# A change to a kernel

A Trainium2 kernel in Tile. Each change is traced through the code before it is run; then its result is given, and at the end why.

## The inputs

From the reference program:

~~~python
D_MODEL = 1024
BATCH = 1
SEQ = 256
DEPTH = 1
MEM_LEN = 256
D_CONV = D_MODEL
CONV_KERNEL = 31
D_SHORT = D_MODEL
SHORT_KERNEL = 3
D_POOL = D_MODEL
POOL_WINDOWS = (2, 4, 8, 16)
N_POOL_GROUPS = 4
POOL_GROUP = D_POOL // N_POOL_GROUPS
N_BRANCHES = 3
D_IN_PROJ = 2 * D_CONV + 3 * D_SHORT + D_POOL + N_BRANCHES * D_MODEL
N_XHEADS = 4
XHEAD_DIM = D_MODEL // N_XHEADS
N_EXPERTS = 32
TOP_K = 4
D_EXPERT = D_MODEL
SWIGLU_LIMIT = 7.0
SWIGLU_ALPHA = 1.702
EXPERT_BLOCK = 128
DEEPNORM_ALPHA = float((2 * DEPTH) ** 0.25)
DEEPNORM_BETA = float((8 * DEPTH) ** -0.25)
LN_EPS = 1e-5
DEPTH_2 = 2
HEAD_DIM = 64
N_SB_HEADS = 8
N_MOBA_HEADS = 8
N_ATT_HEADS = N_SB_HEADS + N_MOBA_HEADS
ATT_W = N_ATT_HEADS * HEAD_DIM
SB_QBLOCK = 128
MOBA_BLOCK = 256
MOBA_TOPK = 3
MOBA_QBLOCK = 32
N_RET_HEADS = 4
RET_DK = D_MODEL // N_RET_HEADS
RET_DV = 2 * RET_DK
RET_QK_W = N_RET_HEADS * RET_DK
RET_V_W = N_RET_HEADS * RET_DV
RET_CHUNK = 128
D_FF = -(-8 * D_MODEL // 768) * 256
def setup_inputs(seed=0):
    out = dict(first_inputs(seed))
    for name, value in second_inputs(seed + 1).items():
        if name != "x":
            out[name + "_2"] = value
    return out
def setup_inputs(seed=0):
    import zlib
    import numpy as np
    out = dict(_drawn_inputs(seed))
    spreads = {}
    factors = {'mem_ln_g': 4.962,
     'mem_ln_b': 2.891,
     'ln_a_b': 4.214,
     'b_a_out': 3.791,
     'b_gu': 8.0,
     'b_down': 8.0,
     'ret_gn_2': 2.883}
    for name, (base, spread) in spreads.items():
        noise = np.random.default_rng([zlib.crc32(name.encode()), seed]).standard_normal(out[name].shape)
        drawn = base * np.exp(spread * noise) if base else spread * noise
        out[name] = __import__('jax').numpy.asarray(drawn.astype(out[name].dtype))
    for name, factor in factors.items():
        out[name] = (out[name] * factor).astype(out[name].dtype)
    return out
~~~

## The kernel

This version passes the check below. Parts that the changes do not touch are left out, as marked.

~~~python
import math
from collections import deque
from contextlib import ExitStack
import numpy as np
import concourse.bass as bass
import concourse.tile as tile
from concourse import mybir
from concourse._compat import with_exitstack
F32 = mybir.dt.float32
F32R = mybir.dt.float32r
I32 = mybir.dt.int32
AF = mybir.ActivationFunctionType
# ... lines 13 to 15 left out
D = 1024
T = 256
NCH = 8
NE = 32
CAP = 64
DFF = 2816
NFF = DFF // 128
# ... lines 23 to 30 left out
HB = 3
# ... lines 32 to 37 left out
AHD = (0, 0, 0, 2)
# ... lines 39 to 70 left out
def _slices(w, cols):
    b = w[:, cols]
    return [b[k * 128:(k + 1) * 128] for k in range(b.shape[0] // 128)]
# ... lines 74 to 79 left out
def _blk(j):
    return slice(j * 256, (j + 1) * 256)
# ... lines 82 to 89 left out
def host_layout(inp):
    A = {k: np.asarray(v) for k, v in inp.items()}
# ... lines 92 to 97 left out
    for n, w in VECS:
# ... lines 99 to 101 left out
        elif n == "conv_b_w":
# ... lines 103 to 109 left out
    def wi(s, j):
        return _slices(win, slice(sec[s] * 1024 + j * 256, sec[s] * 1024 + j * 256 + 256))
# ... lines 112 to 118 left out
    for g in range(4):
        sl += _slices(A["pool_w"][0, g], slice(0, 256))
# ... lines 121 to 129 left out
    r["wpre"], _ = _pack(sl)
# ... lines 131 to 140 left out
    for rows in ((slice(512, 1024), slice(0, 512)) if FIRST else (slice(0, 512), slice(512, 1024))):
# ... lines 142 to 159 left out
    for rows in (slice(0, 1536), slice(1536, 2048)):
# ... lines 161 to 163 left out
    r["wpost"], _ = _pack(sl)
# ... lines 165 to 176 left out
    ci = np.empty((4, 16), np.float32)
    for g, w in enumerate((2, 4, 8, 16)):
        ci[g] = 1.0 / np.minimum(np.arange(16) + 1, w)
    cst.append(np.broadcast_to(ci.reshape(1, 64), (128, 64)))
    r["cst"] = np.ascontiguousarray(np.concatenate(cst, axis=1).astype(np.float32))
    pos = np.arange(T, dtype=np.float32)
    k = np.arange(128)
    q = np.arange(128)
    def tables(dim, rows):
        inv = (np.float32(10000.0) ** (-np.arange(0, dim, 2, dtype=np.float32) / np.float32(dim))).astype(np.float32)
        ang = (pos[:, None] * inv[None, :]).astype(np.float32)
        c, s = np.cos(ang).T, np.sin(ang).T
        rep = rows // c.shape[0]
        return np.tile(c, (rep, 1)), np.tile(s, (rep, 1))
    cm, sm = tables(64, 128)
    cr, sr = tables(256, 128)
    caus = np.where(k[:, None] >= q[None, :], 0.0, NEG)
    strict = (k[:, None] < q[None, :])
    parts = [cm, sm, caus, 0.0 * caus, caus, strict, later]
    r["cst2"] = np.ascontiguousarray(np.concatenate([p.astype(np.float32) for p in parts], axis=1))
    r["cst3"] = np.ascontiguousarray(np.concatenate([cr, sr], axis=1).astype(np.float32))
    parts = []
    for h in range(4):
        lg = np.log1p(-(2.0 ** (-5.0 - h)))
        d = q[None, :] - k[:, None]
        d0 = np.where(d >= 0, np.exp(lg * np.maximum(d, 0)), 0.0)
        d1 = np.exp(lg * (d + 128))
        parts += [d0 / 16.0, d1 / 16.0]
    r["dec"] = np.ascontiguousarray(np.concatenate([p.astype(np.float32) for p in parts], axis=1))
    return {n: np.ascontiguousarray(v) for n, v in r.items()}
INS = ["xT", "memT", "cols", "wpre", "wadb", "cb", "wpost", "rw", "rb", "wgu", "wdn", "bgu", "bdn", "cst", "cst2", "cst3", "cst4", "dec"]
class Weights:
    GR = 4
    def __init__(self, B, dram, share):
        self.B, self.dram, self.share = B, dram, share
        self.i = self.j = 0
        self.ready = deque()
        self.ins = ()
        self.raw = {}
        self.cur = None
        self.place = {}
        self.aside = 0
    def load(self, g, parts=None):
        if parts is None and (g in self.raw or g >= self.dram.shape[0]):
            return
        if g not in self.raw:
            self.raw[g] = self.B.raw.tile([128, 16, 256], F32, tag="raw", name="wraw")
        n = 4 if g == 0 else 1
        for i in parts or range(n):
            w = slice(16 * i // n, 16 * (i + 1) // n)
            self.B.nc.sync.dma_start(self.raw[g][:, w], self.dram[g][:, w])
    def split(self, eng=None):
        g, s = divmod(self.j, 16)
        self.load(g)
        nc = self.B.nc
        src = self.raw[g][:, s:s + self.GR, :]
        if self.aside and self.j // self.GR in self.aside:
            eng = nc.gpsimd
        if self.j in self.place:
            wh, wl = self.place.pop(self.j)
        else:
            wh = self.B.wp.tile([128, self.GR, 256], F32R, tag="wh", name="wh")
            wl = self.B.wp.tile([128, self.GR, 256], F32R, tag="wl", name="wl")
        self.ins = (nc.scalar.activation(wh, src, AF.Copy).ins,
                    (eng or nc.vector).tensor_tensor(wl, src, wh.bitcast(F32), op=ALU.subtract).ins)
        self.ready.append((wh, wl))
        self.j += self.GR
        if s + self.GR == 16:
            del self.raw[g]
    def prefetch(self, n, eng=None):
        while self.j < self.i + n * self.GR:
            self.split(eng)
    def next(self):
        k = self.i % self.GR
        if k == 0:
            if self.i == self.j:
                self.split()
            self.cur = self.ready.popleft()
        self.i += 1
# ... lines 256 to 261 stand in the diff
    B = Block()
    B.nc = nc
    B.tc = tc
    V, S, G, PE = nc.vector, nc.scalar, nc.gpsimd, nc.tensor
    cp = ctx.enter_context(tc.tile_pool(name="cp", bufs=1))
    B.raw = ctx.enter_context(tc.tile_pool(name="raw", bufs=RB))
    tp = ctx.enter_context(tc.tile_pool(name="tp", bufs=TP))
    ps = ctx.enter_context(tc.tile_pool(name="ps", bufs=4, space=PSUM))
    def tmp(shape=(128, 256), tag="t", dt=F32, bufs=None):
        return tp.tile(list(shape), dt, tag=tag, name="tmp_" + tag, bufs=bufs)
    def psum(shape, tag="mm", bufs=None):
        return ps.tile(list(shape), F32, tag=tag, name="ps_" + tag, bufs=bufs)
    X0 = cp.tile([128, NCH, T], F32, name="X0")
    cols = cp.tile([128, NCOL], F32, name="cols")
    cst = cp.tile([128, A["cst"].shape[1]], F32, name="cst")
    ones = cp.tile([128, 128], F32, name="ones")
    mean = cp.tile([128, 128], F32, name="mean")
    eps5 = cp.tile([128, 1], F32, name="eps5")
    eps6 = cp.tile([128, 1], F32, name="eps6")
    G.memset(eps5, 1e-5)
    G.memset(ones, 1.0)
    G.memset(mean, 1.0 / D)
    G.memset(eps6, 1e-6)
    o = 0
    def part(w):
        nonlocal o
        o += w
        return cst[:, o - w:o]
    ident, cinv = part(128), part(64)
    def col(name, c, w=1):
        return cols[:, COL[name] + c:COL[name] + c + w]
    S.activation(tmp((128, 1), tag="junk", bufs=2), eps5, AF.Sigmoid)
    wst = Weights(B, A["wpre"], 0)
    for h in range(2):
        nc.sync.dma_start(X0[:, 4 * h:4 * h + 4], A["xT"][:, 4 * h:4 * h + 4])
        wst.load(0, (range(1), range(1, 4))[h])
    nc.sync.dma_start(cols, A["cols"])
    bg = deque()
    def paced():
        es = ExitStack()
        for i in (*wst.ins, *also):
            es.enter_context(tc.issue_after(i))
        return es
    also = []
    def pump(n):
        if not bg:
            return
        with paced() if pace[0] else ExitStack():
            for _ in range(min(n, len(bg))):
                bg.popleft()()
    pace = [True]
    spare = [lambda: None]
    class Part:
        def __init__(self, st, XH, XL, width):
            self.st, self.XH, self.XL, self.width = st, XH, XL, width
            self.pts = [psum([128, width]) for _ in range(2)]
            self.k = 0
        def run(self, n):
            for k in range(self.k, self.k + n):
                wh, wl = self.st.next()
                for m in range(2):
                    w = slice(m * 128, m * 128 + 128)
                    PE.matmul(self.pts[m], wh[:, w], self.XH[:, k, :self.width], start=(k == 0), stop=False)
# ... lines 325 to 330 stand in the diff
        n = len(kcs)
        with ExitStack() as es:
            for i, kc in enumerate(kcs):
                wh, wl = st.next()
                if i in mid:
                    es.enter_context(tc.issue_after(mid[i]()))
                for m in range(2):
                    w = slice(m * 128, m * 128 + 128)
                    PE.matmul(pts[m], wh[:, w], XH[:, kc, :width], start=(i == 0), stop=False)
                    PE.matmul(pts[m], wh[:, w], XL[:, kc, :width], start=False, stop=False)
                    PE.matmul(pts[m], wl[:, w], XH[:, kc, :width], start=False, stop=(i == n - 1))
                if i % 4 == 3:
                    pump(taps // 2)
        if ahead:
            st.prefetch(ahead)
        def out():
            for m in range(2):
                evac(m, pts[m])
        if rest is None:
            out()
        else:
            rest.append(out)
        pump(taps % 2)
    def product_tok(st, XH, XL, kcs, evac, taps=0):
        spare[0]()
        pts = [psum([128, 256]) for _ in range(2)]
        n = len(kcs)
        for i, kc in enumerate(kcs):
            wh, wl = st.next()
            for t in range(2):
                x = slice(t * 128, t * 128 + 128)
                PE.matmul(pts[t], XH[:, kc, x], wh, start=(i == 0), stop=False)
                PE.matmul(pts[t], XH[:, kc, x], wl, start=False, stop=False)
                PE.matmul(pts[t], XL[:, kc, x], wh, start=False, stop=(i == n - 1))
            if i % 4 == 3:
                pump(taps // 2)
        for t in range(2):
            evac(t, pts[t])
    R8 = list(range(NCH))
    def broad(pool, tag):
        t = pool.tile([128, 2, NCH, T + 4], F32, tag=tag, name="wide")
        return t[:, 0].bitcast(F32R), t[:, 1].bitcast(F32R)
    def columns(H, L, *vs):
        for k, v in enumerate(vs):
            split(H[:, :, T + k], L[:, :, T + k], v)
    def scaled(H, L, c, x, g):
        i = S.activation(H[:, c, :T], x, AF.Copy, scale=g)
        V.scalar_tensor_tensor(L[:, c, :T], x, g, H[:, c, :T].bitcast(F32), op0=ALU.mult, op1=ALU.subtract)
        return i.ins
    def aside(p, n):
        a = tmp((128, 4), tag="aug", bufs=8)
        V.tensor_copy(a[:, :n], p[:, T:T + n])
        return a
    def split(dst_h, dst_l, src):
        return (S.activation(dst_h, src, AF.Copy).ins,
                V.tensor_tensor(dst_l, src, dst_h.bitcast(F32), op=ALU.subtract).ins)
    def behind(*ins):
        es = ExitStack()
        for i in ins:
            es.enter_context(tc.issue_after(i))
        return es
    def spread(dst, v, E):
        for t in range(2):
            d = tmp((128, 128))
            if E is S:
                i = S.activation(d, ident, AF.Copy, scale=v[:, t:t + 1])
            else:
                i = E.tensor_scalar(d, ident, v[:, t:t + 1], None, op0=ALU.mult)
            j = PE.matmul(dst[:, t * 128:t * 128 + 128], ones, d, start=True, stop=True)
        return j.ins
    class Stat:
        def __init__(self, center):
            self.center = center
            self.n = 0
            self.ins = None
            self.t = tp.tile([128, 2, T], F32, tag="stat", name="stat", bufs=2)
            self.late = []
        def add(self, r):
            n = self.n
# ... lines 410 to 415 left out
            elif n == 0:
# ... lines 417 to 426 left out
        def sums(self):
# ... lines 428 to 430 left out
            for i in range(1 + self.center):
                for t in range(2):
                    w = slice(128 * t, 128 * t + 128)
                    xs = [self.t[:, i, w]] + [x[i][:, w] for x in self.late]
                    for n, x in enumerate(xs):
                        i_ = PE.matmul(e[:, i, t:t + 1], x, mean[:, 0:1], start=(n == 0), stop=(n == 2))
            return i_.ins
        def roots(self, eps):
# ... lines 439 to 441 left out
            if self.center:
# ... lines 443 to 450 left out
                S.activation(mu, b, AF.Copy)
# ... lines 452 to 486 left out
    ADA = cp.tile([128, 96], F32, name="ADA")
# ... lines 488 to 491 left out
    def silu_c(pool, after=None):
# ... lines 493 to 498 left out
    def vector_ada(n=1):
        for _ in range(n):
# ... lines 501 to 507 left out
            with paced():
                if i < POOLED[where[0]]:
                    G.tensor_tensor(w[:, i, :], w[:, i, :], cbs[0], op=ALU.mult)
                    S.activation(w[:, i, :], w[:, i, :], AF.Copy, accum_out=ADA[:, k:k + 1])
# ... lines 512 to 518 left out
    rwx = cp.tile([128, NCH, 33], F32, name="rwx")
    rc = cp.tile([128, 2, NE], F32, name="rc")
    gain_ = cp.tile([128, 4, 8], F32, name="gain_")
    sc = cp.tile([128, NCH, 4], F32, name="sc")
    kc = cp.tile([128, 4], F32, name="kc")
    k12 = cp.tile([128, 2, NCH], F32, name="k12")
    mod = ADA.rearrange("p (l s c) -> p l s c", l=2, s=6)
    def gain(n):
        l, i = divmod(n, 2)
        V.scalar_tensor_tensor(gain_[:, n], mod[:, l, 1 + 3 * i], 1.0, col("norm_gains_2", 8 * n, 8), op0=ALU.add, op1=ALU.mult)
    def norm_constants():
# ... lines 530 to 535 left out
        PE.matmul(p, ones, sc, start=True, stop=True)
        V.tensor_reduce(kc, p.rearrange("p c k -> p k c"), axis=AX.X, op=ALU.add)
        V.tensor_scalar(kc[:, 3:4], kc[:, 3:4], 1e-6, None, op0=ALU.add)
# ... lines 539 to 559 left out
    with tc.tile_pool(name="wp", bufs=3, reuse_waits="tile") as wp:
# ... lines 561 to 565 left out
        def single(dt=F32):
            return cp.tile([128, NCH, T], dt, tag="z", name="z")
# ... lines 568 to 570 left out
        XH, XL = pair("A", F32R)
        for h in range(2):
            s = slice(4 * h, 4 * h + 4)
            split(XH[:, s], XL[:, s], X0[:, s])
# ... lines 575 to 577 left out
        def conv_ops(c):
# ... lines 579 to 583 left out
            def other(k):
                w = ap_[:, c, 2 + k:2 + k + T]
                t = tmp(tag="n", bufs=NB)
                S.activation(t, w, AF.Copy, scale=col("conv_a_w", c * 31 + k))
# ... lines 588 to 598 left out
        for j in range(4):
            a1 = []
            product(wst, XH, XL, R8, lambda m, p: a1.append(p), taps=TAPS[0])
# ... lines 602 to 606 left out
            product(wst, XH, XL, R8, glu, taps=TAPS[0])
# ... lines 608 to 610 left out
        pads = cp.tile([128, 3 * 544 + 516], F32, tag="z", name="pads")
# ... lines 612 to 614 left out
        for j in range(4):
            def pool_in(m, p, j=j):
                S.activation(up[:, m, 16:], p, AF.Identity, bias=col("b_in", 40 + 2 * j + m))
            product(wst, XH, XL, R8, pool_in, taps=TAPS[1])
# ... lines 619 to 635 left out
        for j in range(4):
# ... lines 637 to 641 left out
            product(wst, XH, XL, R8, gate_c, taps=TAPS[2])
            us = []
            def v_bc(m, p, j=j):
# ... lines 645 to 648 left out
                S.activation(u, q[:, 0:T], AF.Copy, scale=col("conv_b_w", c * 3))
# ... lines 650 to 652 left out
            product(wst, XH, XL, R8, v_bc, taps=TAPS[2])
# ... lines 654 to 658 left out
            product(wst, XH, XL, R8, gate_b, taps=TAPS[2])
        M = single()
        for g in range(4):
            def pw(m, p, g=g):
                c = 2 * g + m
                S.activation(M[:, c, :], p, AF.Copy, scale=col("pool_scale", c))
            product(wst, PH, PL, [2 * g, 2 * g + 1], pw, taps=TAPS[3])
        for j in range(4):
# ... lines 667 to 671 left out
            product(wst, XH, XL, R8, gcm, taps=TAPS[4])
        MT = B.raw.tile([128, NCH, T], F32, tag="raw", name="MT")
        nc.scalar.dma_start(MT, A["memT"])
        st = Stat(True)
        for c in range(NCH):
            st.add(MT[:, c, :])
        for j in range(4):
# ... lines 679 to 683 left out
            product(wst, XH, XL, R8, gate, taps=TAPS[5])
# ... lines 685 to 689 left out
            product(wst, YH, YL, R8, yb, taps=TAPS[6])
# ... lines 691 to 694 left out
        SG, KT = pair("D")
        for j in range(4):
            def ga(m, p, j=j):
                S.activation(SG[:, 2 * j + m, :], p, AF.Sigmoid, bias=col("b_in", 48 + 2 * j + m))
            product(wst, XH, XL, R8, ga, taps=TAPS[7])
        def keys(j):
            def kk(m, p):
                S.activation(KT[:, 2 * j + m, :], p, AF.Copy)
            product(wst, MH, ML, R8, kk, taps=TAPS[8])
        def vals(j):
            def vv(t, p):
                S.activation(VT[:, j, t, :], p, AF.Copy)
            product_tok(wst, MH, ML, R8, vv, taps=TAPS[8])
# ... lines 708 to 710 left out
        pump(1000)
# ... lines 712 to 716 left out
        spare[0] = early
# ... lines 718 to 726 left out
        for j in range(4):
# ... lines 728 to 734 left out
            product(wst, AH, AL, R8, ya)
# ... lines 736 to 740 left out
        H1 = cp.tile([128, NCH, T + 2], F32R, tag="z", name="H1")
        L1 = pre.tile([128, NCH, T + 2], F32R, tag="A", name="L1")
        columns(H1, L1, col("ln1_g", 0, 8), col("ln1_b", 0, 8))
        QT = SG
        st = Stat(True)
        for j in range(4):
            def ev(m, p, j=j):
                c = 2 * j + m
                V.scalar_tensor_tensor(X1[:, c, :], X0[:, c, :], ALPHA, p, op0=ALU.mult, op1=ALU.add)
                st.add(X1[:, c, :])
                st.ins = scaled(H1, L1, c, X1[:, c, :], col("ln1_g", c))
            product(wst, QH, QL, R8, ev)
        rb1 = tmp(tag="rb", bufs=1)
        st1 = st
        def roots1():
            r = st1.roots(eps5)
            S.activation(rb1, st1.nm[1], AF.Copy)
            return r
        if stop == "x1":
            return debug(X0)
# ... lines 761 to 778 left out
        def turn_probs(h):
# ... lines 780 to 784 left out
            pts = tmp((128, 2, T), tag="pd2", bufs=1)
            V.tensor_copy(pts, pT)
            turned[h] = pts
        def heads_out(h):
            pts = turned.pop(h)
            for m in range(2):
                op = psum([128, T])
                c = 2 * h + m
                for i in range(2):
                    PE.matmul(op, VT[:, h, i, m * 128:m * 128 + 128], pts[:, i, :], start=(i == 0), stop=(i == 1))
                S.activation(OH[:, c, :], op, AF.Copy)
# ... lines 796 to 809 left out
        for j in range(4):
# ... lines 811 to 816 left out
            product(wst, H1, L1, R8, qq, taps=6, width=T + 2, mid=mids.get(j, {}), rest=held if j == 0 else None)
            for c in range(3 * j - 3, min(NCH, 3 * j)):
                if c >= 0:
                    bg.append(lambda c=c: normal(X1, X0, None, None, c, (st1.nm[0], rb1), col("ln1_g", c), col("ln1_b", c)))
            for i, f in enumerate(steps):
                if 0 <= j - i:
                    bg.append(lambda f=f, h=j - i: f(h))
        pump(1000)
# ... lines 825 to 830 left out
        lp = [psum([128, 33], tag="st", bufs=2) for _ in range(2)]
        ssq = tp.tile([128, T], F32, tag="sq", name="ssq", bufs=2)
        for j in range(4):
            def ev(m, p, j=j):
                c = 2 * j + m
                V.scalar_tensor_tensor(X0[:, c, :], X0[:, c, :], ALPHA, p, op0=ALU.mult, op1=ALU.add)
                if c == 0:
                    S.activation(ssq, X0[:, c, :], AF.Square)
                elif c < 6:
                    q = tmp()
                    S.activation(q, X0[:, c, :], AF.Square)
                    G.tensor_tensor(ssq, ssq, q, op=ALU.add)
            product(wst, OH, OL, R8, ev, taps=6)
            if j == 0:
                pump(1000)
            if j == 3:
                late_sq = tmp((128, 2, T), tag="pd2", bufs=1)
                for m in range(2):
                    S.activation(late_sq[:, m], X0[:, 6 + m, :], AF.Square)
            for m in range(2):
                c = 2 * j + m
                for t in range(2):
                    w = slice(t * 128, t * 128 + 128)
                    PE.matmul(lp[t], X0[:, c, w], rwx[:, c], start=(c == 0), stop=(c == 7))
            if j == 3:
                es = psum([128, 2], tag="tp", bufs=2)
                for t in range(2):
                    w = slice(t * 128, t * 128 + 128)
                    PE.matmul(es[:, t:t + 1], ssq[:, w], mean[:, 0:1], start=True, stop=False)
                    for m in range(2):
                        es_ins = PE.matmul(es[:, t:t + 1], late_sq[:, m, w], mean[:, 0:1], start=False, stop=(m == 1)).ins
            with tc.issue_after(es_ins) if j == 3 else ExitStack():
                p = psum([128, 2, 2, 128], tag="tp", bufs=2)
                for m in range(2):
                    for t in range(2):
                        PE.transpose(p[:, t, m], X0[:, 2 * j + m, t * 128:t * 128 + 128], ident)
                S.activation(x2t[:, :, 256 * j:256 * j + 256], p.rearrange("p t m n -> p t (m n)"), AF.Copy)
        nmu, sd = tmp((128, 2), tag="nmu", bufs=1), tmp((128, 2), tag="rsd", bufs=1)
        m2 = tmp((128, 2), tag="mx")
        for t in range(2):
            V.tensor_scalar(nmu[:, t:t + 1], lp[t][:, NE:], -1.0, None, op0=ALU.mult)
        V.tensor_tensor(m2, nmu, nmu, op=ALU.mult)
        V.tensor_tensor(m2, es, m2, op=ALU.subtract)
        S.activation(sd, m2, AF.Sqrt, bias=eps5)
        V.reciprocal(sd, sd)
        L = cp.tile([128, 2, NE], F32, name="L")
        for t in range(2):
            V.scalar_tensor_tensor(L[:, t], rc[:, 0], nmu[:, t:t + 1], lp[t][:, :NE], op0=ALU.mult, op1=ALU.add)
        for t in range(2):
            V.scalar_tensor_tensor(L[:, t], L[:, t], sd[:, t:t + 1], rc[:, 1], op0=ALU.mult, op1=ALU.add)
        nb = tmp((128, 2), tag="sm")
        V.tensor_tensor(nb, nmu, sd, op=ALU.mult)
        S.activation(x2t[:, 0], x2t[:, 0], AF.Identity, scale=sd[:, 0:1], bias=nb[:, 0:1])
        G.tensor_scalar(x2t[:, 1], x2t[:, 1], nmu[:, 1:2], sd[:, 1:2], op0=ALU.add, op1=ALU.mult)
    sums = {}
    def stats(c):
        if c == 0:
            p = psum([128, 2, 5], tag="st", bufs=2)
            sums["a"] = [p[:, t, 0:3] for t in range(2)]
            sums["q"] = [p[:, t, 3:5] for t in range(2)]
            sums["all"] = p
            zero = tmp((128, 10), tag="zero", bufs=1)
            G.memset(zero, 0.0)
            PE.matmul(p.rearrange("p t k -> p (t k)"), ones, zero, start=True, stop=False)
            sums["u"] = broad(B.raw, "raw")
            columns(*sums["u"], k12[:, 0], k12[:, 1], mod[:, 0, 0], mod[:, 0, 0])
        q = tmp()
        if c in QP:
            G.tensor_tensor(q, X0[:, c, :], X0[:, c, :], op=ALU.mult)
        else:
            sums["ins"] = S.activation(q, X0[:, c, :], AF.Square).ins
        scaled(*sums["u"], c, X0[:, c, :], k12[:, 0, c:c + 1])
        for k, x, w in (("a", X0[:, c, :], 3), ("q", q, 2)):
            for t in range(2):
                PE.matmul(sums[k][t], x[:, t * 128:t * 128 + 128], sc[:, c, :w], start=False, stop=(c == 7 and k == "q" and t == 1))
    lead = []
    def begin(n):
        if not lead:
            w = B.raw.tile([128, 2, 8, 256], F32, tag="raw", name="wfirst").bitcast(F32R)
            post_w.place.update({4 * g: (w[:, 0, 4 * g:4 * g + 4], w[:, 1, 4 * g:4 * g + 4]) for g in range(2)})
            post_w.prefetch(2)
            lead.append(Part(post_w, *sums["u"], T + 4))
        lead[0].run(n)
    post_w = Weights(B, A["wpost"], 0)
    spare[0] = lambda: None
    while vec[0]:
        vector_ada()
    with tc.tile_pool(name="moe", bufs=1, reuse_waits="tile") as mo:
        experts(tc, A, B, pre, mo, tmp, psum, X0, (ident, tri, iota, ones, mean), Stat, normal, col, eps5, L, x2t, nmu, sd, bgu, es_ins, stats, spread, norm_constants, begin)
    mid.close()
    if stop == "x3":
        return debug(X0)
    wst = post_w
    wst.aside = ASIDE
    with tc.tile_pool(name="wp2", bufs=3, reuse_waits="tile") as wp, tc.tile_pool(name="post", bufs=1, reuse_waits="tile") as post:
# ... lines 926 to 935 stand in the diff
                    if into:
                        fix(p, into(m))
                    else:
                        evac(m, fix(p))
                k = len(first)
                if lead:
                    pts = lead.pop().pts
                    held.append(lambda: [out(m, pts[m]) for m in range(2)])
                    return
                product(wst, *U, R8, out, taps=taps if k > (UB - 2 if w == 2 else UB3 - 3) else max(taps, UTAP if w == 2 else UT), width=T + w, mid=mid, rest=held if k == UB - 1 and w == 2 else None)
                if chains and k == UB3 - CH:
                    chains.popleft()()
                if not first:
# ... lines 949 to 954 stand in the diff
        held = []
        def modulated(st, n):
            l, i = divmod(n, 2)
            columns(*st.U, mod[:, l, 3 * i], mod[:, l, 3 * i])
            rb = tmp(tag="rb", bufs=1)
            def roots():
                r = st.roots(eps6)
                S.activation(rb, st.nm[1], AF.Copy)
                return r
            def fix(p, y=None):
                a = aside(p, 1)
                t = tmp()
                y = tmp() if y is None else y
                i = V.tensor_tensor(t, p[:, :T], rb, op=ALU.mult).ins
                also[:] = [i, S.activation(y, t, AF.Identity, bias=a[:, 0:1]).ins]
                return y
            def chain():
                for c in range(NCH):
                    bg.append(lambda c=c: normal(X0, None, HH, HL, c, (None, rb), gain_[:, n, c:c + 1], mod[:, l, 3 * i, c:c + 1]))
            def roots_then():
                r = roots()
                held.pop()()
                chain()
                also.clear()
                return r
            for k in range(UB):
                first.append((st.U, 2, fix, {0: {6: st.sums}, 1: {2: roots_then}}.get(k, {})))
        def gated_add(n, XH, XL, kcs, part=False, taps=0):
            l, i = divmod(n, 2)
            st = Stat(False) if not part else None
            U = None
            if n < 3 and not part:
                U = st.U = broad(B.raw, "raw")
                gain(n + 1)
# ... lines 989 to 1000 stand in the diff
            V.tensor_tensor(a, pts[0], cos, op=ALU.mult)
            V.tensor_tensor(b, pts[1], sin, op=ALU.mult)
            G.tensor_tensor(dst[:, 0, :], a, b, op=ALU.subtract)
            V.tensor_tensor(d, pts[1], cos, op=ALU.mult)
            V.tensor_tensor(e, pts[0], sin, op=ALU.mult)
            G.tensor_tensor(dst[:, 1, :], d, e, op=ALU.add)
# ... lines 1007 to 1027 stand in the diff
        s5 = tmp((128, 5, 2), tag="s5", bufs=1)
        V.tensor_copy(s5, sums["all"].rearrange("p t k -> p k t"))
        s1, s4, s6, s2, s3 = (s5[:, k] for k in range(5))
        r4 = tmp((128, 4, 2), tag="r4", bufs=1)
        nmu3, rs3, rm3, rr3 = (r4[:, k] for k in range(4))
        u = [tmp((128, 2), tag="u", bufs=8) for _ in range(6)]
        V.tensor_scalar(nmu3, s1, -1.0, None, op0=ALU.mult)
        V.tensor_tensor(u[0], s1, s1, op=ALU.mult)
        V.tensor_tensor(u[1], s2, u[0], op=ALU.subtract)
        S.activation(u[1], u[1], AF.Sqrt, bias=eps5)
        V.tensor_tensor(u[2], s4, nmu3, op=ALU.mult)
        V.scalar_tensor_tensor(u[2], u[2], 2.0, s3, op0=ALU.mult, op1=ALU.add)
        V.scalar_tensor_tensor(u[2], u[0], kc[:, 1:2], u[2], op0=ALU.mult, op1=ALU.add)
        V.scalar_tensor_tensor(u[3], nmu3, kc[:, 2:3], s6, op0=ALU.mult, op1=ALU.add)
        V.reciprocal(rs3, u[1])
        V.tensor_tensor(u[2], u[2], rs3, op=ALU.mult)
        V.scalar_tensor_tensor(u[2], u[3], 2.0, u[2], op0=ALU.mult, op1=ALU.add)
        V.tensor_tensor(u[4], u[2], rs3, op=ALU.mult)
        root = S.activation(u[4], u[4], AF.Sqrt, bias=kc[:, 3:4]).ins
        V.reciprocal(rm3, u[4])
        V.tensor_tensor(rr3, rm3, rs3, op=ALU.mult)
        nmb = tmp(tag="mu", bufs=1)
        nmc, rrc, rmc, rsc = (psum([128, T], tag=t, bufs=2) for t in ("tp", "st", "st", "tp"))
        rsb = tmp(tag="sq", bufs=2)
        def scale3():
            spread(nmc, nmu3, S)
            S.activation(nmb, nmc, AF.Copy)
            spread(rrc, rr3, V)
            i = spread(rmc, rm3, S)
            i = spread(rsc, rs3, G)
            S.activation(rsb, rsc, AF.Copy)
            return i
        def fix3(p, y=None):
            a = aside(p, 3)
            t = tmp()
            y = tmp() if y is None else y
            V.scalar_tensor_tensor(t, nmb, a[:, 0:1], p[:, :T], op0=ALU.mult, op1=ALU.add)
            if F3:
                i = V.tensor_tensor(t, t, rrc, op=ALU.mult).ins
                w = tmp()
                j = S.activation(w, rmc, AF.Identity, scale=a[:, 1:2], bias=a[:, 2:3]).ins
                G.tensor_tensor(y, t, w, op=ALU.add)
                also[:] = [i, j]
                return y
            V.tensor_tensor(t, t, rrc, op=ALU.mult)
            i = V.scalar_tensor_tensor(t, rmc, a[:, 1:2], t, op0=ALU.mult, op1=ALU.add).ins
            also[:] = [i, S.activation(y, t, AF.Identity, bias=a[:, 2:3]).ins]
            return y
        def chain3():
            def h0(c):
                a = X0[:, c, :]
                E = G if c in GA else V
                E.tensor_tensor(a, a, nmb, op=ALU.add)
                w, v = (tmp(tag="n", bufs=NB) for _ in range(2))
                S.activation(w, rmc, AF.Identity, scale=k12[:, 1, c:c + 1], bias=mod[:, 0, 0, c:c + 1])
                V.scalar_tensor_tensor(v, a, k12[:, 0, c:c + 1], rrc, op0=ALU.mult, op1=ALU.mult)
                E = G if c in GB else V
                E.tensor_tensor(v, v, w, op=ALU.add)
                split(HH[:, c, :], HL[:, c, :], v)
            def back(c):
                x = X0[:, c, :]
                if BK:
                    G.tensor_tensor(x, x, rsb, op=ALU.mult)
                    S.activation(x, x, AF.Identity, scale=col("ln3_g", c), bias=col("ln3_b", c))
                else:
                    V.scalar_tensor_tensor(x, x, col("ln3_g", c), rsb, op0=ALU.mult, op1=ALU.mult)
                    G.tensor_scalar(x, x, col("ln3_b", c), None, op0=ALU.add)
            for c in range(NCH):
                bg.append(lambda c=c: h0(c))
            backs.extend(lambda c=c: back(c) for c in range(NCH))
        backs = []
        def now():
            i = scale3()
            held.pop()()
            return i
        chains.append(chain3)
        for k in range(UB3):
            first.append((sums["u"], 4, fix3, {1: {K3: now}}.get(k, {})))
        due = deque(int(x) for x in DUE)
        def later():
            vector_ada(due.popleft() if due else 1)
        spare[0] = later
        where[0] = 1
        if FIRST:
            silu_c(post, root)
        else:
            with tc.issue_after(silu_c(post, root)):
                S.preload_act_table_set("natural_log_exp_and_others")
        with tc.tile_pool(name="att", bufs=1, reuse_waits="tile") as at:
            c2 = at.tile([128, A["cst2"].shape[1]], F32, name="cst2")
# ... lines 1118 to 1120 left out
            OH = at.tile([128, NCH, T], F32R, name="OH")
            OL = at.tile([128, NCH, T], F32R, name="OL")
            def wide(tag="e", bufs=4):
                return at.tile([128, 384], F32, tag=tag, bufs=bufs, name=tag)
            def values(c, aT, VT, base):
# ... lines 1126 to 1132 left out
                S.activation(OH[:, c, :], p, AF.Copy)
# ... lines 1134 to 1138 left out
            for half in (1, 0):
                qkv[half] = [at.tile([128, 4, T], F32, tag=n, bufs=2, name=n) for n in ("KT", "QT")] + [at.tile([128, 2, 512], F32, tag="VT", bufs=2, name="VT")]
            def project(n, half, taps):
                KT, QT, VT = qkv[half]
                if n != "v":
                    dst = {"k": KT, "q": QT}[n]
                    for j in range(2):
                        into = None
                        if half == 0:
                            def ev(m, p, dst=dst, j=j):
                                S.activation(dst[:, 2 * j + m, :], p, AF.Copy, scale=0.125 if dst is QT else 1.0)
                            if dst is KT:
                                def into(m, j=j):
                                    return KT[:, 2 * j + m, :]
                        else:
                            got = []
                            def ev(m, p, dst=dst, j=j, got=got):
# ... lines 1156 to 1158 left out
                        project_h(ev, taps=taps, into=into)
                    return
                for j in range(2):
                    def vv(t, p, j=j):
                        S.activation(VT[:, t, 256 * j:256 * j + 256], p, AF.Copy)
                    product_tok(wst, HH, HL, R8, vv, taps=taps)
            state, aT = {}, {}
            last_exp = [None]
            def sb_scores(h):
                c, x = divmod(h, 2)
                KT, QT, _ = qkv[0]
                row = slice(64 * x, 64 * x + 64)
# ... lines 1171 to 1193 left out
            def mb_scores(h):
                g, r = divmod(h, 4)
                KT, QT, _ = qkv[1]
                row = slice(32 * r, 32 * r + 32)
# ... lines 1198 to 1205 left out
                for q in range(2):
                    w = slice(128 * q, 128 + 256 * q)
                    V.tensor_tensor_reduce(s[:, w], sp_[:, w], caus3[:, w], 0.125, 8.0 * NEG, op0=ALU.add, op1=ALU.max, accum_out=mx[:, q:q + 1])
                V.tensor_scalar(mx, mx, -1.0, None, op0=ALU.mult)
                for q in range(2):
                    w = slice(128 * q, 128 + 256 * q)
                    last_exp[0] = S.activation(s[:, w], s[:, w], AF.Exp, bias=mx[:, q:q + 1], accum_out=sm[:, q:q + 1])
                V.reciprocal(sm, sm)
                for q in range(2):
                    w = slice(128 * q, 128 + 256 * q)
# ... lines 1216 to 1237 left out
            for i, (n, half) in enumerate(QKV):
                if i == HB:
                    schedule(*heads[FIRST], FIRST)
                project(n, half, PJ[i])
            pump(1000)
# ... lines 1243 to 1246 left out
            pump(PP)
            gated_add(0, OH, OL, list(range(4 * FIRST, 4 * FIRST + 4)), part=True, taps=PT)
            pump(1000)
# ... lines 1250 to 1252 left out
        if stop == "y0":
            return debug(X0)
        st = ffn(st, 1)
        if stop == "f0":
            return debug(X0)
        modulated(st, 2)
        with tc.tile_pool(name="ret", bufs=1, reuse_waits="tile") as rt:
# ... lines 1260 to 1307 left out
            for h in range(4):
# ... lines 1309 to 1312 left out
                for j in range(2):
                    def gg(m, p, j=j):
                        S.activation(sg[:, 2 * j + m, :], p, AF.Silu)
                    project_h(gg, taps=4)
                pump(1000)
                for dst in (QR, KR):
                    got = []
                    def ev(m, p, dst=dst, got=got):
# ... lines 1321 to 1323 left out
                    project_h(ev)
                for j in range(2):
                    def vv(t, p, j=j):
                        S.activation(vt[:, t, 256 * j:256 * j + 256], p, AF.Copy)
                    product_tok(wst, HH, HL, R8, vv)
                retain(h, QR, KR, vt, sg)
            gated_add(2, OH, OL, list(range(12)), part=True, taps=2)
            pump(1000)
            st = gated_add(2, OH, OL, list(range(12, 16)))
        if stop == "y1":
            return debug(X0)
        st = ffn(st, 3)
        nm = st.finish(eps6)
        for c in range(NCH):
            y = tmp()
            V.scalar_tensor_tensor(y, X0[:, c, :], col("final_norm_2", c), nm[1], op0=ALU.mult, op1=ALU.mult)
            nc.sync.dma_start(out[:, c, :], y)
def experts(tc, A, B, pre, mo, tmp, psum, X0, consts, Stat, normal, col, eps5, L, x2t, nmu, sd, bgu, es_ins, stats, spread, norm_constants, begin):
    nc = tc.nc
    V, S, G, PE = nc.vector, nc.scalar, nc.gpsimd, nc.tensor
    ident, tri, iota, ones, mean = consts
    def small(shape, name, dt=F32):
        return mo.tile(list(shape), dt, name=name)
# ... lines 1347 to 1350 left out
    def raw(shape, name):
        if turn_raw[0] == KH:
            turn_raw[0] += 1
            turn_raw[1] = 1
            return head.tile(shape, F32, name=name)
        tag = PAT[(turn_raw[0] - turn_raw[1]) % len(PAT)]
        turn_raw[0] += 1
        if tag:
            return pre.tile(shape, F32, tag=tag, name=name)
        return B.raw.tile(shape, F32, tag="raw", name=name)
    def load(i):
# ... lines 1362 to 1364 left out
        e = slice(2 * i, 2 * i + 2)
# ... lines 1366 to 1380 left out
    row = [slice(64 * x, 64 * x + 64) for x in range(2)]
# ... lines 1382 to 1392 left out
    gt = small([128, 2, NE], "gt")
# ... lines 1394 to 1402 left out
    V.tensor_tensor(eq, L, fourth, op=ALU.is_equal)
    V.tensor_tensor(gt, L, fourth, op=ALU.is_gt)
# ... lines 1405 to 1407 left out
    V.tensor_reduce(cnt, gt, axis=AX.X, op=ALU.add)
# ... lines 1409 to 1414 left out
    V.tensor_tensor(mask, mask, gt, op=ALU.add)
# ... lines 1416 to 1429 left out
        V.tensor_tensor(ex, ex, mask, op=ALU.mult)
    V.tensor_reduce(sm, ex, axis=AX.X, op=ALU.add)
# ... lines 1432 to 1434 left out
    def gather(i, then=None):
        e = slice(2 * i, 2 * i + 2)
        St, GS = (tmp((128, 2, 2, CAP)) for _ in range(2))
# ... lines 1438 to 1468 left out
    acc = X0
    def residual():
# ... lines 1471 to 1474 left out
        S.activation(mu, b[:, 0], AF.Copy)
        for c in range(NCH):
            normal(X0, X0, None, None, c, (mu, b[:, 1]), col("ln2_g", c), col("ln2_b", c))
    def biases(bdn):
# ... lines 1479 to 1483 left out
        for c in range(NCH):
            p = psum([128, T], tag="tp", bufs=2)
            PE.matmul(p, bdn[:, c * 128:c * 128 + 128], gT, start=True, stop=True)
            V.scalar_tensor_tensor(acc[:, c, :], X0[:, c, :], ALPHA, p, op0=ALU.mult, op1=ALU.add)
# ... lines 1488 to 1511 left out
    def overflow(work):
        with tc.For_i(0, NE, 1) as e:
# ... lines 1514 to 1520 left out
            at = work.tile([128, D], F32, tag="actT", name="ato")
            actT = at.rearrange("p (k s) -> p k s", k=NCH)
# ... lines 1523 to 1526 left out
            for r in range(2):
# ... lines 1528 to 1543 left out
                banks = [psum([128, 512]) for _ in range(4)]
# ... lines 1545 to 1552 left out
                yb = [psum([128, 512], tag="st", bufs=2) for _ in range(2)]
# ... lines 1554 to 1562 left out
    for i in range(NE // 2):
# ... lines 1564 to 1568 left out
        if i == 0:
            once.close()
            work = es.enter_context(tc.tile_pool(name="work", bufs=1, reuse_waits="tile"))
# ... lines 1572 to 1598 left out
        yb = [psum([128, 512], tag="st", bufs=2) for _ in range(2)]
        Y = work.tile([128, D], F32, tag="Y", name="Y")
        last_pair = i == NE // 2 - 1
        for j in range(2):
# ... lines 1603 to 1610 left out
            S.activation(Y[:, 512 * j:512 * j + 256], yb[j][:, :256], AF.Copy)
# ... lines 1612 to 1620 left out
def kernel(**inputs):
# ... lines 1622 to 1625 left out
    aps = {n: nc.dram_tensor(f"in_{n}", arrays[n].shape, F32, kind="ExternalInput").ap() for n in INS}
# ... lines 1627 to 1632 left out
~~~

## The check

Each version is built for the chip and then run in the instruction-level simulator with its race detector on. The run must end, and the outputs must be finite and agree with the reference within bounds. A version can fail by a data race, a semaphore race, a deadlock, NaN or inf, wrong values, a read of memory that it has not written, or a refusal by the build. The simulator fills memory that was never written with NaN and refuses most reads of bytes that still belong to an earlier tile. Tile gives a tile its slot at its first write; tiles of one tag take their slots in the order in which the code first writes them, while other ready work may be reordered; a deadlock over slots is found when the kernel is built. The race detector takes semaphore waits and drains, with what follows from them, as order. Queue order serves between TensorE's matmuls and transposes, except in the row-tile case below; on another engine it does not order a compute instruction's write after an earlier compute instruction's read, whatever the distance. It also counts as data races, when nothing orders them, two engines on one PSUM bank and 32-partition quadrant, reads included; two matmuls from different row tiles of one tiling mode into one bank and quadrant; and two Pool instructions in which different Q7 cores both read or both write the same 16 partitions, the cores being counted from each operand's start partition. A wait on an engine's compute instruction covers its earlier compute instructions. Most reads of SBUF or PSUM bytes last written under another tensor's name are refused, padding included.

## Change 1, to the kernel above

~~~diff
--- before.py
+++ after.py
@@ -256,6 +256,12 @@
         return self.cur[0][:, k, :], self.cur[1][:, k, :]
 class Block:
     pass
+class Chunks:
+    def __init__(self, tiles, part):
+        self.tiles, self.part = tiles, part
+    def __getitem__(self, at):
+        c = at[-2]
+        return self.tiles[c // 4][:, self.part, c % 4, at[-1]]
 @with_exitstack
 def program(ctx: ExitStack, tc: tile.TileContext, A, out, stop=None):
     nc = tc.nc
@@ -325,6 +331,34 @@
                     PE.matmul(self.pts[m], wh[:, w], self.XL[:, k, :self.width], start=False, stop=False)
                     PE.matmul(self.pts[m], wl[:, w], self.XH[:, k, :self.width], start=False, stop=(k == NCH - 1))
             self.k += n
+    def parts(t):
+        h, l = t[:, 0], t[:, 1]
+        joint[id(h)] = h, t
+        return h, l
+    joint = {}
+    def product2(st, XH, kcs, evac, taps=0, ahead=0):
+        spare[0]()
+        both = joint[id(XH)][1]
+        pts = [psum([128, 2, T]) for _ in range(2)]
+        n = len(kcs)
+        for i, kc in enumerate(kcs):
+            wh, wl = st.next()
+            for m in range(2):
+                w = slice(m * 128, m * 128 + 128)
+                PE.matmul(pts[m], wh[:, w], both[:, :, kc, :], start=(i == 0), stop=False)
+                PE.matmul(pts[m][:, 0], wl[:, w], XH[:, kc, :], start=False, stop=(i == n - 1))
+            if i % 4 == 3:
+                pump(taps // 2)
+        if ahead:
+            st.prefetch(ahead)
+        for m in range(2):
+            evac(m, pts[m])
+        pump(taps % 2)
+    def folded(p):
+        t, y = tmp(), tmp()
+        S.activation(t, p[:, 1], AF.Copy)
+        V.tensor_tensor(y, p[:, 0], t, op=ALU.add)
+        return y
     def product(st, XH, XL, kcs, evac, taps=0, width=T, mid={}, rest=None, ahead=0):
         spare[0]()
         pts = [psum([128, width]) for _ in range(2)]
@@ -926,10 +960,11 @@
         B.wp = wp
         nones = post.tile([128, 128], F32, name="nones")
         G.memset(nones, -1.0)
-        HH = cp.tile([128, NCH, T], F32R, tag="z", name="HH")
-        HL = post.tile([128, NCH, T], F32R, name="HL")
+        hs = [cp.tile([128, 2, 4, T], F32R, tag="z", name="H0"), post.tile([128, 2, 4, T], F32R, name="H1")]
+        HH, HL, HB = Chunks(hs, 0), Chunks(hs, 1), Chunks(hs, slice(None))
+        joint[id(HH)] = HH, HB
         first = deque()
-        def project_h(evac, taps=0, into=None):
+        def project_h(evac, taps=0, into=None, evac2=None):
             if first:
                 U, w, fix, mid = first.popleft()
                 def out(m, p):
@@ -949,6 +984,8 @@
                     pump(1000)
                     bg.extend(backs)
                     backs.clear()
+            elif evac2:
+                product2(wst, HH, R8, evac2, taps=taps)
             else:
                 product(wst, HH, HL, R8, evac, taps=taps)
         chains = deque()
@@ -989,12 +1026,16 @@
             for j in range(4):
                 def ev(m, p, j=j):
                     c = 2 * j + m
-                    V.scalar_tensor_tensor(X0[:, c, :], p, mod[:, l, 2 + 3 * i, c:c + 1], X0[:, c, :], op0=ALU.mult, op1=ALU.add)
+                    for p in (p[:, 0], p[:, 1]) if len(p.shape) == 3 else (p,):
+                        V.scalar_tensor_tensor(X0[:, c, :], p, mod[:, l, 2 + 3 * i, c:c + 1], X0[:, c, :], op0=ALU.mult, op1=ALU.add)
                     if not part:
                         st.add(X0[:, c, :])
                     if U:
                         st.ins = scaled(*U, c, X0[:, c, :], gain_[:, n + 1, c:c + 1])
-                product(wst, XH, XL, kcs, ev, taps=taps, ahead=AHD[j] if U else 0)
+                if len(kcs) == NFF:
+                    product2(wst, XH, kcs, ev, taps=taps, ahead=AHD[j] if U else 0)
+                else:
+                    product(wst, XH, XL, kcs, ev, taps=taps, ahead=AHD[j] if U else 0)
             return st
         def rotary(pts, cos, sin, dst):
             a, b, d, e = (tmp() for _ in range(4))
@@ -1007,21 +1048,20 @@
         def ffn(st, n):
             modulated(st, n)
             with tc.tile_pool(name="ffn", bufs=1, reuse_waits="tile") as fp:
-                FH = fp.tile([128, NFF, T], F32R, name="FH")
-                FL = fp.tile([128, NFF, T], F32R, name="FL")
+                FH, FL = parts(fp.tile([128, 2, NFF, T], F32R, name="F"))
                 for j in range(NFF // 2):
                     sgs = []
                     def gt(m, p):
                         sg = tmp()
                         S.activation(sg, p, AF.Silu)
                         sgs.append(sg)
-                    project_h(gt)
+                    project_h(gt, evac2=lambda m, p: gt(m, folded(p)))
                     def upp(m, p, j=j):
                         c = 2 * j + m
                         x = tmp()
                         V.tensor_tensor(x, p, sgs[m], op=ALU.mult)
                         split(FH[:, c, :], FL[:, c, :], x)
-                    project_h(upp)
+                    project_h(upp, evac2=lambda m, p: upp(m, folded(p)))
                 return gated_add(n, FH, FL, list(range(NFF)))
         with behind(sums["ins"]):
             table = S.activation(tmp((128, 1), tag="junk", bufs=2), eps5, AF.Sqrt).ins
~~~

### Trace

1. The diff, in order.
 - Class `Chunks`: indexes two tiles by `c = at[-2]`, tile `c // 4`, slot `c % 4`.
 - `parts`, `joint`, `product2`: one PSUM tile `[128, 2, T]` per `m` (tag "mm", 4 buffers), with one matmul of `wh` over both parts and one of `wl` into `[:, 0]`.
 - `folded`: ScalarE copies the second half, VectorE adds the first.
 - `HH`/`HL` become two chunk tiles `H0` (cp, tag "z") and `H1` (post), with views `HH, HL, HB`.
 - `project_h` gains `evac2`.
 - `gated_add`: a loop over one or two halves of `p`, and `product2` when `len(kcs) == NFF`.
 - `ffn`: `FH`, `FL` become parts of one tile, and both projections pass `evac2`.

2. `Chunks` shapes. `HH[:, c, :]` gives `at = (:, c, :)`, so `at[-2] = c`. For c = 0, tile 0, slot 0. For c = 3, tile 0, slot 3. For c = 7, tile 1, slot 3. The result is `tiles[c // 4][:, 0, c % 4, :]`, `[128, 256]`. `both[:, :, kc, :]` with `HB` has `at[-2] = kc` and part `slice(None)`, giving `[128, 2, 256]`. `XH[:, kc, :width]` and `XH[:, kc, x]` in `product` and `product_tok` also have `kc` at -2. The indexing is sound.

3. Space. `HH` was 8 × 256 × 4 = 8192 bytes a partition; `H0` is 2 × 4 × 256 × 4 = 8192, and `H1` equals the old `HL`. `FH` plus `FL` was 2 × 22 × 1024 = 45056 bytes; `F` is the same. No growth.

4. PSUM in `product2`. `[128, 2, 256]` float32 is 2048 bytes, exactly one bank, and 512 output columns is the limit of one matmul. Could the shared bank lose a sum? At i = 0 the start matmul covers all 512 columns, so every column is overwritten and its bit set. `wl` then adds to columns 0..255. At i = 1 `wh` adds to all 512. At the last trip `wl` closes with `stop`. Only one start is issued in that bank, so the Trainium skill's PSUM page, where a start clears a whole bank's bits, finds no second group to harm. The second half's last matmul has `stop=False`; that page says the last flag has no observable effect on hardware. The sum is wh·XH + wl·XH in half 0 and wh·XL in half 1, the same three terms as before.

5. `folded`. Could both engines meet in the bank? ScalarE reads `p[:, 1]` into `t`, and VectorE's add reads `t`, so it waits for the copy. VectorE takes one PSUM input and one SBUF input. In `gated_add` the two VectorE updates each read one half and chain through `X0`, so Tile orders them. For `product` the PSUM tile has two dimensions and the tuple `(p,)` is used.

6. Lookup by identity. `joint[id(h)] = h, t` keeps `h` alive, and `FH` is the same object that reaches `product2` as `XH`. For `HH` the pair is `HH, HB`. `len(kcs) == NFF` is 22, met only by the ffn call. The attention and retention calls have 4, 12 or another 4 chunks in the printed lines, and go to `product`.

7. New names. `H0`, `H1`, `hs` and `both` meet no printed reader of another meaning that matters. `HB` does: the module has `HB = 3`. Assignment inside `program` in `HH, HL, HB = Chunks(hs, 0), Chunks(hs, 1), Chunks(hs, slice(None))` makes `HB` local to the whole of `program`. Who reads it as the number? The attention loop has
 `for i, (n, half) in enumerate(QKV):`
 `    if i == HB:`
 `        schedule(*heads[FIRST], FIRST)`
 and this loop stands in `program` itself, inside `with` blocks and in no nested function. So it reads the local object.

8. The loop by hand. Before: i = 0, 1, 2 only project, and i = 3 first calls `schedule(*heads[FIRST], FIRST)`. After: `0 == HB` compares an int with a `Chunks`, which defines no `__eq__`, so it is False. i = 3 is also False, and so is the last trip. No exception arises, and the call is silently skipped on every trip.

9. What the call supplied. It queues on `bg` the work of the heads of the first half, whose results go by `values` into `OH[:, c, :]` (`S.activation(OH[:, c, :], p, AF.Copy)`) and into `OL`. `pump(1000)` after the loop can run only what is in `bg`, so it produces nothing for those heads. The body of `schedule` is left out, but its arguments name the half `FIRST`. Lines 1243 to 1246 are also left out; by the printed form they can concern the other half, and the printed code leaves the first half to the `HB` call alone.

10. The first reader. `gated_add(0, OH, OL, list(range(4 * FIRST, 4 * FIRST + 4)), part=True, taps=PT)` runs `product` over four chunks of `OH` and `OL`: 0..3 or 4..7 depending on `FIRST`. The matmuls of each trip read `XH[:, kc, :256]` and `XL[:, kc, :256]` of `OH` and `OL`, tiles made fresh in the pool `att`. Could another writer fill those chunks? The other half's heads fill the other four. No printed line sets `OH` to anything beforehand. The read therefore meets bytes that `OH` never wrote: either fresh memory or bytes left by a tile of a pool closed earlier, such as `moe`.

11. Remaining places. `ffn` and the retention part run later and would be sound alone. The `evac2` lambdas call `gt` and `upp` inside the same trip, so late binding of `sgs` does no harm.

12. Weighing. The PSUM packing, the most elaborate new access, holds by step 4. The rebinding of `HB` is certain on every schedule: the first half of the attention heads is never scheduled, and the partial output projection reads chunks of `OH` and `OL` that nobody wrote. That read is met before any value comparison. The forecast is a read of unwritten or foreign memory.

Verdict before the run: it reads memory that it has not written, or goes out of bounds (chance of passing: 4 in 100).

### Result

The version read memory that it had not written, or went out of bounds.

~~~text
RuntimeError: Attempt to read data for sbuf tensor OH_9922 (id: 1206) accessed memory that's potentially conflicting with
  - wdn_9533 (line 1399, id: 1165)
~~~

## Trying a fix

Steps 7 to 10 found this fault. The message names their unwritten read, `OH_9922` (id 1206), over bytes last held by `wdn_9533` (line 1399, id 1165). The repair must leave `HB` as 3 for `if i == HB:`; renaming the new view restores every reader.

~~~diff
--- before.py
+++ after.py
@@ -962,6 +962,6 @@
         G.memset(nones, -1.0)
         hs = [cp.tile([128, 2, 4, T], F32R, tag="z", name="H0"), post.tile([128, 2, 4, T], F32R, name="H1")]
-        HH, HL, HB = Chunks(hs, 0), Chunks(hs, 1), Chunks(hs, slice(None))
-        joint[id(HH)] = HH, HB
+        HH, HL, HBOTH = Chunks(hs, 0), Chunks(hs, 1), Chunks(hs, slice(None))
+        joint[id(HH)] = HH, HBOTH
         first = deque()
         def project_h(evac, taps=0, into=None, evac2=None):
~~~

With no assignment to `HB` left in `program`, the loop compares with the module's 3, and the trip i = 3 calls `schedule` again, so the heads of the first half fill their chunks of `OH` and `OL`. No tile or byte is added. The remaining risk is in what the stopped run never reached: `product2` with its one-bank sums, `folded`, and left-out readers of `HH`. The printed accesses there are ordered and the shapes agree, so a pass is likely. Chance of passing: 88 in 100.

The patched version passed the check.

The run confirms that the refused read was the only failure: the version ends with outputs within bounds, though it was not run on a chip. The patch cures the fault and gives up nothing of the change, as the one-bank sums, `folded` and the joined tiles all stay. The forecast that `schedule` fills the missing chunks of `OH` and `OL` rested on its left-out body, and the pass bears it out. No second place needed mending.

## Why change 1 failed

The deciding rule is Python's scoping, seen in the code: an assignment anywhere in `program` makes the name local to the whole function. Before the change `program` had no such assignment in the printed lines, so `if i == HB:` read the module's 3. The refusal of foreign bytes comes from the message. A chip would be harmed too: as far as the printed lines show, with the body of `schedule` left out, the heads of the half `FIRST` are never computed and leftover bytes enter the output projection (not run).

The trace in hindsight. The forecast was right. Step 7 decided it, by asking who else reads `HB`; steps 8 to 10 followed it to the first reader. Step 10 left open "either fresh memory or bytes left by a tile of a pool closed earlier"; the message settles it as bytes of an earlier tile. Step 9 rested on left-out lines, the body of `schedule` and the lines before `pump(PP)`; the results bear it out. Step 4's recount holds: 2 × 256 × 4 = 2048 bytes, one bank, one start. Step 3's 45056 = 2 × 22 × 1024 holds. The patched version keeps the PSUM packing, `folded` and the `joint` lookup as the change wrote them, so the conclusions of steps 4 to 6 agree with a passing check.

To carry over. When a change assigns a new short name inside a large function, search the whole function for reads of the same name as a module constant, for without a `global` or `nonlocal` declaration the assignment makes the name local to the function, and every read that runs after the assignment, there or in a nested function that does not bind the name itself, gets the new object. A number compared by `==` with an object that defines no `__eq__` gives False and raises nothing.
